# A change to a kernel

A Trainium2 kernel in Tile. Each change is traced through the code before it is run; then its result is given, and at the end why.

## The inputs

From the reference program:

~~~python
D_MODEL = 1024
BATCH = 1
SEQ = 256
DEPTH = 1
HEAD_DIM = 64
MIX_W = D_MODEL // 2
N_BRANCH = 3
POOL_WINDOWS = (2, 4, 8, 16)
POOL_GROUPS = len(POOL_WINDOWS)
POOL_GC = MIX_W // POOL_GROUPS
NSA_HEADS = MIX_W // HEAD_DIM
NSA_KV_GROUPS = 2
NSA_HPG = NSA_HEADS // NSA_KV_GROUPS
CMP_LEN = 32
CMP_STRIDE = 16
CMP_HID = 4 * HEAD_DIM
SEL_LEN = 64
N_SEL = 16
WINDOW = 512
FOX_HEADS = MIX_W // HEAD_DIM
Q_BLOCK = 128
N_EXPERTS = 32
TOP_K = 4
D_FF = D_MODEL
SWIGLU_LIMIT = 7.0
SWIGLU_ALPHA = 1.702
MOE_BLOCK = 256
LN_EPS = 1e-5
NEG_INF = -1e30
SCALE = HEAD_DIM ** -0.5
ALPHA = (2 * DEPTH) ** 0.25
BETA = (8 * DEPTH) ** -0.25
FORGET_BIAS_LO = 1.0
FORGET_BIAS_HI = 6.0
SPLIT_SIZES = (
    MIX_W,
    NSA_HEADS * HEAD_DIM,
    N_BRANCH * 2 * NSA_KV_GROUPS * HEAD_DIM,
    N_BRANCH * NSA_HEADS,
    3 * FOX_HEADS * HEAD_DIM,
    FOX_HEADS,
    N_BRANCH * D_MODEL,
)
SPLIT_IDX = tuple(sum(SPLIT_SIZES[:i + 1]) for i in range(len(SPLIT_SIZES) - 1))
def setup_inputs(seed: int = 0) -> dict:
    key = jax.random.key(seed)
    ks = jax.random.split(key, 24)
    L, D = DEPTH, D_MODEL
    def nrm(k, shape, scale):
        return jax.random.normal(k, shape, jnp.float32) * scale
    b_in = nrm(ks[2], (L, IN_WIDTH), 0.02)
    b_in = b_in.at[:, FOX_F_OFFSET:FOX_F_OFFSET + FOX_HEADS].add(
        jnp.linspace(FORGET_BIAS_LO, FORGET_BIAS_HI, FOX_HEADS))
    return {
        'x': nrm(ks[0], (BATCH, SEQ, D), 1.0),
        'w_in': nrm(ks[1], (L, D, IN_WIDTH), D ** -0.5),
        'b_in': b_in,
        'pool_w': nrm(ks[3], (L, POOL_GROUPS, POOL_GC, POOL_GC), POOL_GC ** -0.5),
        'pool_b': nrm(ks[4], (L, POOL_GROUPS, POOL_GC), 0.02),
        'pool_scale': 1.0 + nrm(ks[5], (L, MIX_W), 0.02),
        'cmp_pos': nrm(ks[6], (L, 2, CMP_LEN, HEAD_DIM), 0.02),
        'cmp_w1': nrm(ks[7], (L, 2, CMP_LEN * HEAD_DIM, CMP_HID), (CMP_LEN * HEAD_DIM) ** -0.5),
        'cmp_b1': nrm(ks[8], (L, 2, CMP_HID), 0.02),
        'cmp_w2': nrm(ks[9], (L, 2, CMP_HID, HEAD_DIM), CMP_HID ** -0.5),
        'cmp_b2': nrm(ks[10], (L, 2, HEAD_DIM), 0.02),
        'w_up': nrm(ks[11], (L, N_BRANCH, MIX_W, D), MIX_W ** -0.5),
        'w_o': nrm(ks[12], (L, D, D), BETA * D ** -0.5),
        'ln1_g': 1.0 + nrm(ks[13], (L, D), 0.02),
        'ln1_b': nrm(ks[14], (L, D), 0.02),
        'router_w': nrm(ks[15], (L, D, N_EXPERTS), D ** -0.5),
        'router_b': nrm(ks[16], (L, N_EXPERTS), 0.01),
        'moe_w1': nrm(ks[17], (L, N_EXPERTS, D, 2 * D_FF), D ** -0.5),
        'moe_b1': nrm(ks[18], (L, N_EXPERTS, 2 * D_FF), 0.02),
        'moe_w2': nrm(ks[19], (L, N_EXPERTS, D_FF, D), BETA * D_FF ** -0.5),
        'moe_b2': nrm(ks[20], (L, N_EXPERTS, D), 0.02),
        'ln2_g': 1.0 + nrm(ks[21], (L, D), 0.02),
        'ln2_b': nrm(ks[22], (L, D), 0.02),
    }
def setup_inputs(seed=0):
    import zlib
    import numpy as np
    out = dict(_drawn_inputs(seed))
    spreads = {}
    factors = {'pool_b': 3.627,
     'pool_scale': 4.145,
     'cmp_pos': 21.538,
     'cmp_b1': 8.0,
     'cmp_b2': 8.0,
     'router_b': 3.544,
     'moe_b1': 8.0,
     'moe_b2': 6.374,
     'ln2_g': 7.588,
     'ln2_b': 7.797}
    for name, (base, spread) in spreads.items():
        noise = np.random.default_rng([zlib.crc32(name.encode()), seed]).standard_normal(out[name].shape)
        drawn = base * np.exp(spread * noise) if base else spread * noise
        out[name] = __import__('jax').numpy.asarray(drawn.astype(out[name].dtype))
    for name, factor in factors.items():
        out[name] = (out[name] * factor).astype(out[name].dtype)
    return out
~~~

## The kernel

This version passes the check below. Parts that the changes do not touch are left out, as marked.

~~~python
from contextlib import ExitStack
import numpy as np
import concourse.bass as bass
import concourse.tile as tile
from concourse import mybir
from concourse.bass import ds
from concourse._compat import with_exitstack
F32 = mybir.dt.float32
F32R = mybir.dt.float32r
BF = mybir.dt.bfloat16
I32 = mybir.dt.int32
U32 = mybir.dt.uint32
AF = mybir.ActivationFunctionType
OP = mybir.AluOpType
AX = mybir.AxisListType
PSUM = bass.MemoryType.PSUM
D = 1024
T = 256
E = 32
FF = 1024
K = 4
SLOTS = 64
ALPHA = 2.0 ** 0.25
EPS = 1e-5
NEG = -1e30
NA = 8
NB = 8
NC = 5
WARM_X = 24, 3, 3, 3, 14
WARM_R = 3, 10, 8
SUMS = 8
MID = 13
LIMIT = 7.0
C_GM = 3360
class Pinned:
    def __init__(self, tc, engine):
        self.tc, self.engine = tc, engine
    def __getattr__(self, name):
        f = getattr(self.engine, name)
        return lambda *a, **k: self.tc.keep_in_program_order(f(*a, **k))
@with_exitstack
def hybrid(ctx: ExitStack, tc: tile.TileContext, A, out, dbg=None):
    nc = tc.nc
    PE, DVE, ACT = Pinned(tc, nc.tensor), Pinned(tc, nc.vector), Pinned(tc, nc.scalar)
    GPS = Pinned(tc, nc.gpsimd)
    A = {n: a[0] for n, a in A.items()}
    def dump(name, src):
        if dbg and name in dbg:
            nc.gpsimd.dma_start(dbg[name], src)
    ring_a = ctx.enter_context(tc.tile_pool(name="ring_a", bufs=NA, side="left"))
    consts = ctx.enter_context(tc.tile_pool(name="consts", bufs=1, side="left"))
# ... lines 52 to 54 left out
    def new_w():
        r = order[turn[0] % len(order)]
        turn[0] += 1
        return rings[r].tile([128, 2048], F32, name="w")
    def load_w(src, k, c):
        v = new_w()[:, :k * c].rearrange("p (k c) -> p k c", k=k)
        i = nc.sync.dma_start(v, src)
        if 'c' in rings:
            tc.keep_in_program_order(i)
        return v
    def split(hi, lo, src, copy=nc.vector.tensor_copy, sub=nc.vector):
        copy(hi, src)
        return sub.tensor_tensor(lo, src, hi.bitcast(F32), op=OP.subtract).ins
    def mm3(p, a, b, first, last, pe=nc.tensor, **kw):
        ah, al = a
        bh, bl = b
        pe.matmul(p, ah, bh, start=first, stop=False, **kw)
        pe.matmul(p, ah, bl, start=False, stop=False, **kw)
        pe.matmul(p, al, bh, start=False, stop=last, **kw)
    ident = consts.tile([128, 128], F32, name="ident")
    ident_b = consts.tile([128, 128], BF, name="ident_b")
    iota_e = consts.tile([128, E], F32, name="iota_e")
    nc.gpsimd.iota(iota_e, pattern=[[1, E]], base=0, channel_multiplier=0,
                   allow_small_or_imprecise_dtypes=True)
    iota_s = consts.tile([128, SLOTS], F32, name="iota_s")
    nc.gpsimd.iota(iota_s, pattern=[[1, SLOTS]], base=1, channel_multiplier=0,
                   allow_small_or_imprecise_dtypes=True)
    before = consts.tile([128, 128], BF, name="before")
    ones_b = consts.tile([128, 128], BF, name="ones_b")
    nc.vector.memset(ones_b, 1.0)
    eps_c = consts.tile([128, 1], F32, name="eps_c")
    nc.vector.memset(eps_c, EPS)
    rws = consts.tile([128, 2, 8, E], F32, name="rws")
    rw, rwg = rws[:, 0], rws[:, 1]
    rb = consts.tile([1, E], F32, name="rb")
    cnts = consts.tile([1, E + 1], I32, name="cnts")
    rbg = cnts[:, :E].bitcast(F32)
    b1T = consts.tile([128, 16, E], F32, name="b1T")
    x1 = consts.tile([128, 2, D], F32, name="x1")
    def statistics(st):
        mv = lp.tile([128, 2], F32, name="bn_mv", bufs=2)
        DVE.bn_aggr(mv, st)
        rs = lp.tile([128, 1], F32, name="rstd", bufs=2)
        ACT.activation(rs, mv[:, 1:2], AF.Sqrt, bias=eps_c, scale=1.0)
        return mv[:, 0:1], rs
    mx = ExitStack()
    lp = ctx.enter_context(tc.tile_pool(name="late", bufs=1, side="right"))
    xp = ctx.enter_context(tc.tile_pool(name="ring_x", bufs=2, side="right", reuse_waits="tile"))
    lw = ExitStack()
    wp = lw.enter_context(tc.tile_pool(name="latew", bufs=1, side="right", reuse_waits="tile"))
    ps = mx.enter_context(tc.tile_pool(name="mixps", bufs=2, space=PSUM))
    ex = ExitStack()
    mp = ex.enter_context(tc.tile_pool(name="early", bufs=1, side="left"))
    mf = ex.enter_context(tc.tile_pool(name="earlyf", bufs=1, side="left"))
    wk = ex.enter_context(tc.tile_pool(name="earlywk", bufs=2, side="left"))
    jp = wk.tile([128, 128], F32, name="jp", tag="pu")
    nc.gpsimd.iota(jp, pattern=[[1, 128]], base=0, channel_multiplier=-1,
                   allow_small_or_imprecise_dtypes=True)
    nc.vector.tensor_scalar(ident, jp, 0.0, None, op0=OP.is_equal)
    nc.vector.tensor_scalar(ident_b, jp, 0.0, None, op0=OP.is_equal)
    nc.vector.tensor_scalar(before, jp, 0.0, None, op0=OP.is_gt)
    def mm_tile(cols=256):
        return ps.tile([128, 512], F32, name="mm", bufs=3)[:, :cols]
# ... lines 118 to 123 left out
    def win(*cols):
        w = new_w().rearrange("p (k c) -> p k c", k=8)
        o = 0
        for c0, c1 in cols:
            nc.sync.dma_start(w[:, :, o:o + c1 - c0], wr[:, :, c0:c1])
            o += c1 - c0
        return w
    rows = mp.tile([128, 128], F32, name="rows")
    nc.vector.memset(rows, 0.0)
    nrow = [0]
    def put_rows(src, n):
        r = nrow[0]
        nc.sync.dma_start(rows[r:r + n, :src.shape[-1]], src)
        nrow[0] += n
        return r
    def seg(a, b):
        return A['b_in'][a:b].rearrange("(r c) -> r c", c=128)
    def win_tile():
        return new_w().rearrange("p (k c) -> p k c", k=8)
    def win_part(w, o, c0):
        nc.sync.dma_start(w[:, :, o:o + 128], wr[:, :, c0:c0 + 128])
    w_cmp, w_kd, w_vd = win_tile(), win_tile(), win_tile()
    wgf = mp.tile([128, 8, 32], F32, name="wgf", tag="s1")
    R_A = put_rows(seg(0, 1792), 14)
    win_part(w_cmp, 0, 1024)
    R_POS = put_rows(A['cmp_pos'].rearrange("v (j l) d -> (v j) (l d)", l=2), 32)
    win_part(w_cmp, 128, 1152)
    nrow[0] = 64
    R_F = put_rows(seg(1816, 2840), 8)
    win_part(w_kd, 0, 1280)
    R_G = put_rows(seg(C_GM, C_GM + 3072), 24)
    win_part(w_kd, 128, 1536)
    R_GF = put_rows(A['b_in'][3352:3360].unsqueeze(0), 1)
# ... lines 157 to 160 left out
    R_PB = put_rows(A['pool_b'], 4)
    R_PS = put_rows(A['pool_scale'].rearrange("(r c) -> r c", c=128), 4)
# ... lines 163 to 165 left out
    R_L = put_rows(A['ln1_g'].rearrange("(r c) -> r c", c=128), 8)
    put_rows(A['ln1_b'].rearrange("(r c) -> r c", c=128), 8)
    bv = mf.tile([128, 768], F32, name="bv")
# ... lines 169 to 172 left out
    jp2 = wk.tile([128, T], F32, name="jp2", tag="u")
    nc.gpsimd.iota(jp2, pattern=[[1, T]], base=0, channel_multiplier=-1,
                   allow_small_or_imprecise_dtypes=True)
    negb = mf.tile([128, 128], BF, name="negb")
    nc.vector.tensor_scalar(negb, jp, 0.0, NEG, op0=OP.is_gt, op1=OP.mult)
    tri = mp.tile([128, T], F32, name="tri")
    nc.vector.tensor_scalar(tri, jp2, 0.0, -1.0, op0=OP.is_ge, op1=OP.mult)
    cval = wk.tile([128, 256], F32, name="cval", tag="u")
    nc.gpsimd.iota(cval, pattern=[[-128, 2], [0, 8], [16, 16]], base=31, channel_multiplier=-1,
                   allow_small_or_imprecise_dtypes=True)
    cneg = mp.tile([128, 256], BF, name="cneg")
    nc.vector.tensor_scalar(cneg, cval, 0.0, NEG, op0=OP.is_gt, op1=OP.mult)
    cok = mp.tile([128, 256], F32, name="cok")
    nc.vector.tensor_scalar(cok, cval, 0.0, None, op0=OP.is_le)
    bval = mp.tile([128, 8], F32, name="bval")
    nc.gpsimd.iota(bval, pattern=[[-16, 8]], base=0, channel_multiplier=1,
                   allow_small_or_imprecise_dtypes=True)
    blk = mp.tile([128, 8], F32, name="blk")
    nc.vector.tensor_scalar(blk, bval, 0.0, None, op0=OP.is_ge)
    blk2 = mp.tile([128, 8], F32, name="blk2")
    nc.vector.tensor_scalar(blk2, bval, 16.0, None, op0=OP.is_lt)
    nc.vector.tensor_tensor(blk, blk, blk2, op=OP.mult)
    cnt = mp.tile([128, 16], F32, name="cnt")
    nc.gpsimd.iota(cnt, pattern=[[1, 16]], base=1, channel_multiplier=0,
                   allow_small_or_imprecise_dtypes=True)
    rcnt = mp.tile([128, 16], F32, name="rcnt")
    nc.vector.reciprocal(rcnt, cnt)
    warm_p = ps.tile([128, 512], F32, name="sc", bufs=2)[:, :128]
    def warm0(n):
        for i in range(n):
            PE.matmul(warm_p, ones_b, ones_b, start=(i == 0), stop=(i == n - 1))
    def split_pair(w, k):
        return [w[:, v].rearrange("p (k c) -> p k c", k=k) for v in range(2)]
    def hi_lo(k):
        return split_pair(wp.tile([128, 2, 1024], F32R, name="ws", bufs=3), k)
    xh = xp.tile([128, 8, T], F32R, name="xh", tag="w")
    xl = xp.tile([128, 8, T], F32R, name="xl", tag="w")
# ... lines 210 to 222 left out
    bc = lp.tile([128, 128], F32, name="bc")
    bch = lp.tile([128, 24], F32, name="bch")
    def turn_rows(h, pe, dve):
        r = slice(h * 64, (h + 1) * 64)
        p = mm_tile(64)
        pe.transpose(p, rows[r], ident[r, r])
        dve.tensor_copy(bc[:, r], p)
    def col(r):
        return bc[:, r:r + 1]
    def fm(w, c0, parts=None, pe=None, p=None):
        hi, lo = parts or hi_lo(8)
        if not parts:
# ... lines 235 to 244 left out
        return p
    def tokmajor(w, c0, n, dst, bias, pe=nc.tensor):
        q = 1024 // n
        parts = []
# ... lines 249 to 258 left out
    hps = ps.tile([128, 256], F32, name="hps", tag="pv", bufs=1)
    kwin = []
    DVE.tensor_tensor(w0[1], w_cmp[:, :, 0:128], w0[0].bitcast(F32), op=OP.subtract)
    w1 = hi_lo(8)
    split(*w1, w_cmp[:, :, 128:256], ACT.copy, DVE)
    cmp_p = [fm(None, 0, w0, PE, ps.tile([128, 512], F32, name="ptp", bufs=2)[:, :256])]
    kd_parts = [None, None]
    def kd_split(br):
        kd_parts[br] = hi_lo(8)
        split(*kd_parts[br], w_kd[:, :, br * 128:(br + 1) * 128], ACT.copy, DVE)
    kd_split(0)
    turn_rows(0, PE, DVE)
    cmp_p.append(fm(None, 0, w1, PE, ps.tile([128, 512], F32, name="ptp", bufs=2)[:, :256]))
    kd_split(1)
    for i in range(2):
        p = cmp_p[i]
        kw = mp.tile([128, 16, 2, 16], F32, name=f"kwin{i}", tag="kv2", bufs=2)
        nc.gpsimd.memset(kw, 0.0)
        for g in range(2):
            k2 = wk.tile([128, T], F32, name="k2", tag="u")
# ... lines 279 to 290 left out
    nc3 = mf.tile([72, T], BF, name="nc3")
    nc.gpsimd.memset(nc3, 0.0)
    kd = []
    for br in range(2):
        p = fm(None, 0, kd_parts[br])
        kt = mp.tile([128, 2, T], F32, name=f"kd{br}")
# ... lines 297 to 304 left out
    gt = mp.tile([128, 2, 24], F32, name="gt")
    lf = mp.tile([128, 2, 8], F32, name="lf")
    wgh = mp.tile([128, 8, 32], F32R, name="wgh")
    wgl = mp.tile([128, 8, 32], F32R, name="wgl")
# ... lines 309 to 312 left out
    zT = mp.tile([32, T], F32, name="zT")
    nc.scalar.activation(zT, p, AF.Identity, bias=bc[:32, R_GF:R_GF + 1], scale=1.0)
    vd = mp.tile([128, 2, 2, 128], F32, name="vd")
# ... lines 316 to 320 left out
    z = mp.tile([128, 2, 32], F32, name="z")
# ... lines 322 to 325 left out
    a = mp.tile([128, 2, 8], F32, name="fabs")
# ... lines 327 to 330 left out
    for _ in tok:
        pass
    def cmp_load(j2):
        return [load_w(A['cmp_w1'][i].rearrange("(j p) h -> p j h", p=128)[:, j2 * 8:(j2 + 1) * 8, :], 8, 256)
                for i in range(2)]
    def cmp_mm(ws, j2):
        for j in range(8):
            for i in range(2):
                jj = j2 * 8 + j
                o = jj % 2 * 64 + i * 32
                nc.tensor.matmul(hps[o:o + 32, :], kwin[i][:, jj], ws[i][:, j, :], start=(jj < 2), stop=(jj > 13))
    qn = mp.tile([128, 4, T], F32, name="qn")
# ... lines 343 to 350 left out
    nr = wk.tile([40, T], F32, name="nr", tag="u")
# ... lines 352 to 355 left out
    ys = {}
    def y_tiles(n):
        ys[n] = split_pair(wp.tile([128, 2, 1024], F32R, name="ys", bufs=2), 4)
        return ys[n]
    nc.sync.dma_start(bv[:, 256:768], A['b_in'][2840:3352].partition_broadcast(128))
    cb1 = mp.tile([64, 256], F32, name="cb1")
    for i in range(2):
        nc.sync.dma_start(cb1[i * 32:(i + 1) * 32, :], A['cmp_b1'][i].partition_broadcast(32))
    cw2 = mp.tile([128, 2, 2, 64], F32, name="cw2")
    for i in range(2):
        nc.sync.dma_start(cw2[:, i], A['cmp_w2'][i].rearrange("(k p) d -> p k d", p=128))
    cb2 = mp.tile([128, 64], F32, name="cb2")
# ... lines 368 to 371 left out
    pw = mp.tile([128, 4, 128], F32, name="pw")
    nc.sync.dma_start(pw, A['pool_w'].rearrange("g c d -> c g d"))
    y_tiles(0)
    gate = [wp.tile([128, T], F32, name=f"gate{j}") for j in range(8)]
    mg = [wp.tile([128, T], F32, name=f"mg{j}") for j in range(8)]
    qf = mf.tile([128, 4, T], F32, name="qf")
    kf = mf.tile([128, 4, T], F32, name="kf")
    vf = mf.tile([128, 2, 512], F32, name="vf")
# ... lines 380 to 394 left out
    def pool_units():
        yh, yl = ys[0]
        sums = []
        for gi in range(4):
# ... lines 399 to 401 left out
            u = wk.tile([128, T], F32, name="pu", bufs=2)
            nc.scalar.activation(u, p, AF.Identity, bias=col(R_A + gi), scale=1.0)
            s = u
            for lv in range(gi + 1):
                sh = 1 << lv
                s2 = wk.tile([128, T], F32, name="us", bufs=4)
# ... lines 408 to 420 left out
    def pool_out(gi, s, yh, yl):
        p = mm_tile(256)
        nc.tensor.matmul(p, pw[:, gi, :], s, start=True, stop=True)
        yf = wk.tile([128, T], F32, name="yf", tag="u")
        nc.vector.tensor_scalar(yf, p, col(R_PB + gi), col(R_PS + gi), op0=OP.add, op1=OP.mult)
        split(yh[:, gi], yl[:, gi], yf)
    def gate_units(n):
        for c in range(4):
            w = win((C_GM + n * 1024 + c * 256, C_GM + n * 1024 + (c + 1) * 256))
            for i in range(2):
                p = fm(w, i * 128)
                j = c * 2 + i
                nc.scalar.activation(gate[j], p, AF.Tanh, bias=bch[:, n * 8 + j:n * 8 + j + 1], scale=0.5)
                if pending:
                    pending.pop()()
                yield
    def load_up(n, h):
        return load_w(A['w_up'][n].rearrange("(k p) d -> p k d", p=128)[:, :, h * 512:(h + 1) * 512], 4, 512)
# ... lines 439 to 460 left out
    def stream_b():
        yield from fox_units()
        yield from pool_units()
        yield from gate_units(0)
        yield from up_units(0)
        done.append(0)
        yield from gate_units(1)
    def cmp_steps():
        hb = wk.tile([64, 256], F32, name="hb", tag="u")
        hu = wk.tile([64, 256], F32, name="hu", tag="pu")
# ... lines 471 to 473 left out
        h3 = wk.tile([64, 256], F32, name="h3", tag="u")
# ... lines 475 to 480 left out
        w2k = mp.tile([128, 2, 2, 64], F32, name="w2k", tag="s1")
# ... lines 482 to 487 left out
        hT = mp.tile([128, 2, 64], F32, name="hT")
# ... lines 489 to 491 left out
        hv = mp.tile([128, 2, 2, 4, 16], F32, name="hv")
# ... lines 493 to 501 left out
        kcb = mp.tile([128, 2, 2, 16], F32, name="kcb")
        nc.vector.memset(kcb, 0.0)
        for hp in range(2):
# ... lines 505 to 507 left out
        vcs = mp.tile([128, 64], F32, name="vcs")
# ... lines 509 to 514 left out
        sp = ps.tile([128, 512], F32, name="sc", bufs=2)[:, :256]
# ... lines 516 to 521 left out
        cm = mp.tile([128, 16], F32, name="cm")
        nc.vector.tensor_reduce(cm, sp3, axis=AX.X, op=OP.max)
        cp = mp.tile([128, 16, 16], F32, name="cp")
        nc.vector.tensor_tensor(cp, sp3, cm.unsqueeze(2).to_broadcast([128, 16, 16]), op=OP.subtract)
        nc.scalar.activation(cp, cp, AF.Exp, scale=0.125)
        cs = mp.tile([128, 16], F32, name="cs")
        nc.vector.tensor_reduce(cs, cp, axis=AX.X, op=OP.add)
# ... lines 529 to 532 left out
        nc.gpsimd.tensor_tensor(cp, cp, cs.unsqueeze(2).to_broadcast([128, 16, 16]), op=OP.mult)
# ... lines 534 to 539 left out
    vcb = mp.tile([128, 8, 64], F32, name="vcb", tag="kv2", bufs=2)
    ptc = mp.tile([128, T], F32, name="ptc")
    gt4 = gt.rearrange("p t (h b) -> p t h b", b=3)
    COLS = (slice(0, 128), slice(128, 384))
    def score(q, kk, gates, fox):
        S = [ps.tile([128, 512], F32, name="sc", bufs=2) for _ in range(2)]
        P = [wk.tile([128, 384], F32, name="P", bufs=4) for _ in range(2)]
# ... lines 547 to 551 left out
        for hp in range(2):
# ... lines 553 to 559 left out
        nm = wk.tile([128, 2, 2], F32, name="nmx", bufs=4)
        sm = wk.tile([128, 2, 2], F32, name="smx", bufs=4)
        for hp in range(2):
# ... lines 563 to 565 left out
        for hp in range(2):
# ... lines 567 to 572 left out
        for hp in range(2):
# ... lines 574 to 579 left out
    def turn_p(P):
        PT = []
        for hp in range(2):
            tp = ps.tile([128, 512], F32, name="ptp", bufs=2)[:, :384]
            for b in range(3):
                nc.tensor.transpose(tp[:, b * 128:(b + 1) * 128], P[hp][:, b * 128:(b + 1) * 128], ident)
            pt = wk.tile([128, 384], F32, name="PT", bufs=2)
            nc.scalar.copy(pt, tp)
            PT.append(pt)
        return PT
    def pv(yps, PT, vv, first):
        for t in range(2):
            for hp in range(2):
                nc.tensor.matmul(yps[hp * 64:(hp + 1) * 64, t * 128:], vv(t, hp), PT[hp][:, 256 * t:256 + 128 * t],
                                 start=(first and t == 0), stop=False, skip_group_check=True)
    def stream_a():
# ... lines 596 to 604 left out
        def sc(job):
            n, i, br = job
            if n == 1:
                return score(qn[:, i], kd[br][:, i // 2], gt4[:, :, 2 * i:2 * i + 2, br + 1], None)
            return score(qf[:, i], kf[:, i], None, 2 * i)
        P = sc(jobs[0])
        yield
        yield
        for m, (n, i, br) in enumerate(jobs):
            Pn = sc(jobs[m + 1]) if m + 1 < len(jobs) else None
            yield
            PT = turn_p(P)
            yield
            if br == 0:
                yps = ps.tile([128, T], F32, name="yps", tag="pv", bufs=1)
# ... lines 620 to 633 left out
            P = Pn
    sel8 = mf.tile([72, 8], BF, name="sel8")
# ... lines 636 to 639 left out
    def units(n):
        for _ in range(n):
            next(b)
# ... lines 643 to 647 left out
    for _ in stream_a():
        next(b, None)
    ex.close()
    for v in 'bd':
        rings[v] = ctx.enter_context(tc.tile_pool(name=f"ring_{v}", bufs=NB // 2, side="left", reuse_waits="tile"))
    turn[0] = 0
    order[:] = ['b'] * 4 + ['a'] * 4 + ['d'] * 4 + ['a'] * (NA - 4)
    for _ in b:
        pass
    for _ in up_units(1):
        pass
    for _ in gate_units(2):
# ... lines 660 to 668 left out
    for dt in up_units(2, wu):
        mgh.append(wp.tile([128, T], F32R, name="mgh", tag=f"gate{dt}"))
        mgl.append(wp.tile([128, T], F32R, name="mgl", tag=f"mg{dt - 1}") if dt else
                   lp.tile([128, 1024], F32R, name="mgl", tag="ext")[:, :T])
        nc.scalar.mul(mgh[dt], mg[dt], 0.5)
        nc.vector.scalar_tensor_tensor(mgl[dt], mg[dt], 0.5, mgh[dt].bitcast(F32), op0=OP.mult, op1=OP.subtract)
    wos = {}
    def wo_split(k, copy, sub):
        wos[k] = [v.rearrange("p k c -> p (k c)") for v in (y_tiles(3) if k in (0, 1, 4, 5) else hi_lo(1))]
        split(*wos[k], wo[k // 2][:, k % 2], copy, sub)
    def wo_mm(p, t, k, h, first, last, pe=nc.tensor, part=slice(0, 512)):
        s = slice(t * 128, (t + 1) * 128)
        hs = slice(h * 512 + part.start, h * 512 + part.stop)
        mm3(p[h][:, part], (mgh[k][:, s], mgl[k][:, s]), [v[:, hs] for v in wos[k]], first, last, pe, skip_group_check=True)
    stats1 = [lp.tile([128, 4, 6], F32, name=f"stats{t}") for t in range(2)]
    def residual(p, t, h, part=slice(0, 512)):
        c = x1[:, t, h * 512 + part.start:h * 512 + part.stop]
        DVE.scalar_tensor_tensor(c, c, ALPHA, p[h][:, part], op0=OP.mult, op1=OP.add)
    def bn1(t, h, q):
        c = h * 2 + q
        DVE.bn_stats(stats1[t][:, c, :], x1[:, t, c * 256:(c + 1) * 256])
    def center(t, h, s):
        v = x1[:, t, h * 512:(h + 1) * 512]
        DVE.tensor_scalar(v, v, s[0], s[1], op0=OP.subtract, op1=OP.mult)
    def gain(t, h, v, eng=DVE):
        c = slice(h * 512, (h + 1) * 512)
        x = x1[:, t, c]
        eng.tensor_tensor(x, x, gb[:, v, c], op=(OP.mult, OP.add)[v])
    def norm1(t, h, s):
        c = slice(h * 512, (h + 1) * 512)
        v = x1[:, t, c]
        DVE.scalar_tensor_tensor(v, v, s[0], gb[:, 0, c], op0=OP.subtract, op1=OP.mult)
        DVE.scalar_tensor_tensor(v, v, s[1], gb[:, 1, c], op0=OP.mult, op1=OP.add)
    p0 = [mm_tile(512) for _ in range(2)]
    p1 = [ps.tile([128, 512], F32, name="sc", bufs=2) for _ in range(2)]
    for k in range(8):
        wo_split(k, nc.scalar.copy, nc.gpsimd if k in (0, 2) else nc.vector)
# ... lines 706 to 710 left out
    ext = lp.tile([128, 1024], F32, name="ext")
    G = lp.tile([128, 2, E], F32, name="G")
    M = lp.tile([128, 2, E], BF, name="M")
    rk = lp.tile([128, 2, E], F32, name="rk")
    tops, hots = [], []
    def turn_x1(t, p, kq):
        for j in range(4):
            k = kq * 4 + j
            PE.transpose(p[:, j * 128:(j + 1) * 128], x1[:, t, k * 128:(k + 1) * 128], ident)
    def logits(p, xT, kq, w, b):
        for k in range(kq * 4, kq * 4 + 4):
            PE.matmul(p, xT[:, k], w[:, k, :], start=(k == 0), stop=False)
        if kq:
            PE.matmul(p, ident[0:1, 0:1].to_broadcast([1, 128]), b, start=False, stop=True)
    def choose(p, t):
        top = lp.tile([128, 8], F32, name="top", bufs=2)
        DVE.max(top, p)
        ix = lp.tile([128, 8], U32, name="ix", bufs=2)
        DVE.max_index(ix, top, p)
        tops.append(top)
        return ix
    def chosen(ix, t):
        oh = lp.tile([128, K, E], F32, name="oh", bufs=2)
        DVE.tensor_tensor(oh, iota_e[:, None, :].to_broadcast([128, K, E]),
                          ix[:, :K].unsqueeze(2).to_broadcast([128, K, E]), op=OP.is_equal)
        with nc.allow_low_precision("zeros and ones"):
            DVE.tensor_reduce(M[:, t, :], oh.rearrange("p k e -> p e k"), axis=AX.X, op=OP.add)
        hots.append(oh)
    def rank(p, t):
        PE.matmul(p, before, M[:, t], start=True, stop=(t == 0))
        if t:
            PE.matmul(p, ones_b, M[:, 0], start=False, stop=True)
        return p
    def ranked(p, t):
        DVE.scalar_tensor_tensor(rk[:, t], p, 1.0, M[:, t], op0=OP.add, op1=OP.mult)
    S = ext[:, 768:1024].rearrange("p (t x s) -> p t x s", t=2, x=2)
    def slots(src, ts, dve=nc.vector):
        n = src.shape[-1]
        sh = [128, ts.stop - ts.start, n, SLOTS]
        return dve.tensor_tensor(S[:, ts, :n], src.unsqueeze(3).to_broadcast(sh),
                                 iota_s[:, None, None, :].to_broadcast(sh), op=OP.is_equal).ins
    def gather(p, t, ks, n, pe=nc.tensor):
        c = n * SLOTS
        for j, k in enumerate(ks):
            i = pe.matmul(p[:, j * c:(j + 1) * c], x1[:, t, k * 128:(k + 1) * 128],
                          S[:, t, :n].rearrange("p x s -> p (x s)"),
                          start=(t == 0 and j == 0), stop=(t == 1 and k == ks[-1]), skip_group_check=True)
        return i.ins
    ACT.activation(lp.tile([128, 1], F32, name="sq0"), eps_c, AF.Sqrt)
# ... lines 760 to 788 left out
    late2 = ctx.enter_context(tc.tile_pool(name="late2", bufs=1, side="right", reuse_waits="tile"))
    t2, t1 = [late2.tile([128, 2048], F32, name=v) for v in ("t2", "t1")]
    ring_c = ctx.enter_context(tc.tile_pool(name="ring_c", bufs=NC, side="right", reuse_waits="tile"))
# ... lines 792 to 798 left out
    ps = ctx.enter_context(tc.tile_pool(name="moeps", bufs=1, space=PSUM, reuse_waits="tile"))
    def u_tile():
        return ps.tile([128, 512], F32, name="u", bufs=2)
    def acc_tile(t, h):
        return ps.tile([128, 512], F32, name=f"acc{t}{h}")
    def h_tile(c):
        return ps.tile([128, 512], F32, name=f"h{c}")
    def warm(n):
        for i in range(n):
            PE.matmul(acc[0][0][:, :128], ones_b, ones_b, start=(i == 0), stop=(i == n - 1))
    acc = [[acc_tile(0, h) for h in range(2)], None]
# ... lines 810 to 813 left out
    ident_a = lp.tile([128, 128], F32, name="ident_a")
    nc.gpsimd.tensor_scalar(ident_a, ident, ALPHA, None, op0=OP.mult)
    def residuals():
        for t in range(2):
            for h in range(2):
                PE.matmul(acc[t][h], ident_a, x1[:, t, h * 512:(h + 1) * 512], start=False, stop=False,
                                 skip_group_check=True)
# ... lines 821 to 834 left out
    xg = [t2[:, b * 512:(b + 1) * 512].rearrange("p (k s) -> p k s", k=8) for b in range(2)]
    xg.append(rws.rearrange("p v k e -> p (v k e)").rearrange("p (k s) -> p k s", k=8))
    HALF = [range(h * 4, h * 4 + 4) for h in range(2)]
    def spread(e, h, p, copy):
        for x in range(2):
            i = copy(xg[(e + x) % 3][:, h * 4:h * 4 + 4], p.rearrange("p (k x s) -> p k x s", k=4, x=2)[:, :, x])
        return i.ins
# ... lines 842 to 864 left out
    dump('rk', rk)
    last_dve = slots(rk[:, 1:2, 0:2], slice(1, 2), DVE)
    for c in range(2):
        last_pe = gather(pg[c], 1, HALF[c], 2, PE)
        last_act = spread(0, c, pg[c], ACT.copy)
    hs = t1[:, :1024]
    hT = t1[:, 1024:].rearrange("p (j h s) -> p j h s", j=8, h=2)
    wblk = t1[:, 1024:1536]
    a_main = t2[:, 1024:1536].rearrange("p (j s) -> p j s", j=8)
    ys = t2[:, 1536:]
    rows2 = lp.tile([16, 128], F32, name="rows2")
    for v, name in enumerate(('ln2_g', 'ln2_b')):
        tc.keep_in_program_order(nc.sync.dma_start(rows2[v * 8:(v + 1) * 8], A[name].rearrange("(r c) -> r c", c=128)))
    w1v = A['moe_w1'].rearrange("e (k p) f -> e p k f", p=128)
    w2v = A['moe_w2'].rearrange("e (q p r) d -> e p q r d", p=128, r=2)
    def pair(v, j):
        return v[:, j // 2 * 256:(j // 2 + 1) * 256].rearrange("p (c r) -> p r c", r=2)[:, j % 2]
    def gates_and_counts():
        for t in range(2):
            top, oh = tops[t], hots[t]
            nm = lp.tile([128, 1], F32, name="rnm", bufs=2)
            nc.vector.tensor_scalar(nm, top[:, 0:1], -1.0, None, op0=OP.mult)
            ge = lp.tile([128, K], F32, name="ge", bufs=2)
            gs = lp.tile([128, 1], F32, name="gs", bufs=2)
# ... lines 889 to 898 left out
        nc.vector.tensor_reduce(cnts[:, E:], p, axis=AX.X, op=OP.max)
    def find(e, h, p):
        for t in range(2):
            gather(p, t, HALF[h], 2, PE)
        spread(e, h, p, nc.scalar.copy)
    def find_one(src, dst):
        slots(src, slice(0, 2))
        p = u_tile()
        for t in range(2):
            gather(p, t, range(8), 1)
        nc.scalar.copy(dst, p.rearrange("p (k s) -> p k s", k=8))
    SG = ext[:, 512:768].rearrange("p (t d s) -> p t d s", t=2, d=2)
    def weigh(gsrc, x):
        for t in range(2):
            nc.gpsimd.tensor_tensor(SG[:, t], S[:, t, x:x + 1].to_broadcast([128, 2, SLOTS]),
                                    gsrc[:, t].unsqueeze(2).to_broadcast([128, 2, SLOTS]), op=OP.mult)
    def turn_slots(buf, p):
        gT = ext[:, buf * T:(buf + 1) * T]
        for t in range(2):
            PE.transpose(p[:, t * 128:(t + 1) * 128], SG[:, t].rearrange("p d s -> p (d s)"), ident)
        nc.scalar.copy(gT, p[:, :T])
        return gT
    def gemm1(xg, w1):
        hp = [h_tile(c) for c in range(2)]
        for k, c, half in w1.order:
            PE.matmul(hp[c][half * 64:(half + 1) * 64], xg[:, k],
                             w1(k, half * 2 + c), start=(k == 0), stop=(k == 7), skip_group_check=True)
        nc.scalar.copy(hs[:, :512], hp[0])
        nc.vector.tensor_copy(hs[:, 512:], hp[1])
    class Weights:
        def __init__(self, e, one=False):
            self.e, self.one = e, one
            self.order = ([(k, c, half) for c in range(2) for half in range(2) for k in range(8)] if one else
                          [(k, c, half) for k in range(8) for c in range(2) for half in range(2)])
        def block(self, name, k, c):
            cs = slice(c * 512, (c + 1) * 512)
            if name == 'moe_w1':
                src = A[name][ds(self.e, 1), k * 128:(k + 1) * 128, cs]
            else:
                src = w2v[ds(self.e, 1), :, k // 2, k % 2, cs]
            nc.sync.dma_start(wblk, src.rearrange("e p f -> p (e f)"))
            return wblk
    class First(Weights):
        def load(self):
            self.w = [load_w(w1v[self.e][:, k:k + 1, :], 1, 2048) for k in range(8)]
            return self
        def __call__(self, k, c):
            if self.one:
                return self.block('moe_w1', k, c)
            return self.w[k][:, 0, c * 512:(c + 1) * 512]
    class Second(Weights):
        def load(self):
            self.w = [load_w(w2v[self.e][:, q], 2, 1024) for q in range(4)]
            return self
        def __call__(self, k, c):
            if self.one:
                return self.block('moe_w2', k, c)
            return self.w[k // 2][:, k % 2, c * 512:(c + 1) * 512]
    def act_steps(bias, a, g=None, banks=None):
        bv = bias.rearrange("p (h j) -> p j h", h=2)
        pieces = [slice(q * 4, (q + 1) * 4) for q in range(2)]
        js = slice(0, 8)
        if g is not None:
            js = slice(2 * g, 2 * g + 2)
            pieces = [js]
        for i, piece in enumerate(pieces):
            n = piece.stop - piece.start
            p = (banks[i] if banks else u_tile())[:, :n * 128]
            for j in range(n):
                PE.transpose(p[:, j * 128:(j + 1) * 128], pair(hs, piece.start + j), ident)
            nc.vector.tensor_tensor(hT[:, piece], p.rearrange("p (j h s) -> p j h s", j=n, h=2),
                                    bv[:, piece, :].unsqueeze(3).to_broadcast([128, n, 2, SLOTS]), op=OP.add)
        yield
        gate, up = hT[:, js, 0, :], hT[:, js, 1, :]
        nc.vector.tensor_scalar(gate, gate, LIMIT, None, op0=OP.min)
        sg = hs[:, js.start * 128:js.start * 128 + (js.stop - js.start) * 64].rearrange("p (j s) -> p j s", s=64)
        nc.scalar.activation(sg, gate, AF.Sigmoid, scale=1.702)
        nc.vector.tensor_scalar(up, up, LIMIT, -LIMIT, op0=OP.min, op1=OP.max)
        nc.vector.tensor_tensor(sg, sg, gate, op=OP.mult)
        nc.vector.scalar_tensor_tensor(a[:, js], up, 1.0, sg, op0=OP.add, op1=OP.mult)
    def act(*args, **kw):
        for _ in act_steps(*args, **kw):
            pass
        return args[1]
    def gemm2(a, w2):
        yp = u_tile()
        for k, c, half in w2.order:
            if c == 0:
                PE.matmul(yp[half * 64:(half + 1) * 64, :], a[:, k], w2(k, half),
                                 start=(k == 0), stop=(k == 7), skip_group_check=True)
        nc.scalar.copy(ys, yp)
    def scatter(gT, first=False):
        for t in range(2):
            for half in range(2):
                r = slice(half * 64, (half + 1) * 64)
                PE.matmul(acc[t][half], gT[r, t * 128:(t + 1) * 128], ys[r, :],
                                 start=first, stop=False,
                                 skip_group_check=True)
    def gated_biases(b2r):
        p = u_tile()[:E, :T]
        for t in range(2):
            PE.transpose(p[:, t * 128:(t + 1) * 128], G[:, t, :], ident)
        GT = lp.tile([E, T], F32, name="GT")
        nc.vector.tensor_copy(GT, p)
        for t in range(2):
            for h in range(2):
                PE.matmul(acc[t][h], GT[:, t * 128:(t + 1) * 128], b2r[:, h * 512:(h + 1) * 512],
                                 start=False, stop=False, skip_group_check=True)
    def overflow():
        most = nc.values_load(cnts[0:1, E:E + 1], min_val=0, max_val=T)
        with tc.If(most > SLOTS):
            with tc.For_i(0, E, 1) as ei:
                ce = nc.values_load(cnts[0:1, ds(ei, 1)], min_val=0, max_val=T)
                with tc.If(ce > SLOTS):
                    be = lp.tile([128, 16], F32, name="be")
                    nc.vector.tensor_copy(be.unsqueeze(2), b1T[:, :, ds(ei, 1)])
                    gev = lp.tile([128, 2, 1], F32, name="gev")
                    nc.vector.tensor_copy(gev, G[:, :, ds(ei, 1)])
                    rke = lp.tile([128, 2, 1], F32, name="rke")
                    nc.vector.tensor_copy(rke, rk[:, :, ds(ei, 1)])
                    for _ in range(1, T // SLOTS):
                        nc.vector.tensor_scalar(rke, rke, float(SLOTS), None, op0=OP.subtract)
                        find_one(rke, xg[0])
                        weigh(gev, 0)
                        gT = turn_slots(0, u_tile())
                        gemm1(xg[0], First(ei, True))
                        a = act(be, xg[1])
                        gemm2(a, Second(ei, True))
                        scatter(gT)
            slots(rk[:, :, MID + 1:MID + 3], slice(0, 2))
            for h in range(2):
                find(MID + 1, h, u_tile())
    def norm_rows():
        gb2 = new_w().rearrange("p (r c) -> p r c", c=128)
        for q in range(4):
            p = u_tile()
            for j in range(4):
                r = q * 4 + j
                nc.tensor.matmul(p[:, j * 128:(j + 1) * 128], ident[:16, r:r + 1].to_broadcast([16, 128]), rows2,
                                 start=(j == 0), stop=(j == 3), skip_group_check=True)
            nc.scalar.copy(gb2[:, q * 4:(q + 1) * 4], p.rearrange("p (j c) -> p j c", j=4))
        return [gb2[:, i * 8:(i + 1) * 8].rearrange("p r c -> p (r c)") for i in range(2)]
    def gates(e):
        return G[:, :, e:e + 1]
    prev = gT = late = None
    for e in range(E - 1):
        buf, odd = e % 2, e % 2 == 1
        if e == E - 3:
            g2, b2 = norm_rows()
        w1 = First(e).load()
        if 0 < e < E - 2:
            w2 = Second(e - 1).load()
        if e == SUMS:
            b2r = new_w()[:E, :D]
            nc.sync.dma_start(b2r, A['moe_b2'])
        if e:
            weigh(gates(e), buf)
            if odd:
                slots(rk[:, :, e + 1:e + 3], slice(0, 2))
        gemm1(xg[e % 3], w1)
        if e == 0:
            p = u_tile()
            for c in range(4):
                PE.transpose(p[:, c * 128:(c + 1) * 128], pair(b1r, c), ident)
# ... lines 1063 to 1069 left out
        elif e < E - 2:
# ... lines 1071 to 1092 left out
            if e == E - 3:
                scatter(*late)
                gemm2(a, Second(e).load())
        else:
            a = act(b1T[:, :, e], a_main)
            scatter(prev[1])
            gT = turn_slots(buf, u_tile())
            weigh(gates(E - 1), 1)
            gTn = turn_slots(1 - buf, u_tile())
            gemm2(a, Second(e).load())
        prev = (a, gT)
        if e == MID:
            scatter(*late)
            late = None
            overflow()
    banks = [h_tile(c) for c in range(2)]
    for g in range(4):
        hp = banks[g % 2][:, g // 2 * 256:(g // 2 + 1) * 256]
        for k2 in range(2):
            w = new_w().rearrange("p (k h c) -> p k h c", k=4, h=2)
            for h in range(2):
                nc.sync.dma_start(w[:, :, h], w1v[E - 1][:, k2 * 4:(k2 + 1) * 4, h * FF + g * 256:h * FF + (g + 1) * 256])
            for k in range(4):
                for h in range(2):
                    PE.matmul(hp[h * 64:(h + 1) * 64], xg[(E - 1) % 3][:, k2 * 4 + k], w[:, k, h],
                              start=(k2 == k == 0 and g < 2), stop=(k2 == 1 and k == 3), skip_group_check=True)
            if k2 == 0:
                if g:
                    act(b1T[:, :, E - 1], a_main, g - 1)
                else:
                    scatter(prev[1])
        nc.scalar.copy(hs[:, g * 256:(g + 1) * 256], hp)
    act(b1T[:, :, E - 1], a_main, 3)
    a, gT = a_main, gTn
    st = [lp.tile([128, 8, 6], F32, name=f"st{t}") for t in range(2)]
    cuts = [0, 256, 512, 768, 896, 1024]
    def add_columns(c0, c1):
        b = c0 // 512
        cb = slice(c0 % 512, c0 % 512 + c1 - c0)
        for t in range(2):
            PE.matmul(acc[t][b][:, cb], gT[:, t * 128:(t + 1) * 128], ys[:, cb], start=False, stop=True,
                      skip_group_check=True)
        for q in range(c0 // 128, c1 // 128):
            for t in range(2):
                nc.vector.bn_stats(st[t][:, q], acc[t][b][:, q % 4 * 128:(q % 4 + 1) * 128])
    before_last = None
    for c0, c1 in zip(cuts, cuts[1:]):
        w = new_w()[:, :8 * (c1 - c0)].rearrange("p (k c) -> p k c", k=8)
        for r in range(2):
            nc.sync.dma_start(w[:, r::2], w2v[E - 1][:, :, r, c0:c1])
        yp = u_tile()[:, :c1 - c0]
        for k in range(4):
            for h in range(2):
                PE.matmul(yp[h * 64:(h + 1) * 64], a[:, h * 4 + k], w[:, h * 4 + k],
                          start=(k == 0), stop=(k == 3), skip_group_check=True)
        nc.scalar.copy(ys[:, c0 % 512:c0 % 512 + c1 - c0], yp)
        if before_last:
            add_columns(*before_last)
        before_last = (c0, c1)
    add_columns(*before_last)
    ov = out[0].rearrange("(t p) d -> p t d", p=128)
    stats = [statistics(st[t]) for t in range(2)]
    nm = lp.tile([128, 1], F32, name="nm")
    def norm2(t, h, tail=None):
        (mu, rs), c = stats[t], slice(h * 512, (h + 1) * 512)
        d = x1[:, t, c]
        out_q = nc.sync
# ... lines 1160 to 1169 left out
    def scales():
        for _, rs in stats:
            DVE.reciprocal(rs, rs)
        DVE.scalar_tensor_tensor(nm, stats[0][0], -1.0, stats[0][1], op0=OP.mult, op1=OP.mult)
# ... lines 1174 to 1177 left out
_INS = ['x', 'w_in', 'b_in', 'pool_w', 'pool_b', 'pool_scale', 'cmp_pos', 'cmp_w1', 'cmp_b1', 'cmp_w2', 'cmp_b2',
        'w_up', 'w_o', 'ln1_g', 'ln1_b', 'router_w', 'router_b', 'moe_w1', 'moe_b1', 'moe_w2', 'moe_b2',
        'ln2_g', 'ln2_b']
_OUTS = [((1, T, D), 'float32')]
def kernel(**inputs):
# ... lines 1183 to 1186 left out
    for name in _INS:
        a = np.ascontiguousarray(inputs[name])
        arrays[f"in_{name}_dram"] = a
        args[name] = nc.dram_tensor(f"in_{name}_dram", a.shape, mybir.dt.from_np(a.dtype), kind="ExternalInput").ap()
    o = nc.dram_tensor("out_0_dram", _OUTS[0][0], F32, kind="ExternalOutput").ap()
# ... lines 1192 to 1196 left out
~~~

## The check

Each version is built for the chip and then run in the instruction-level simulator with its race detector on. The run must end, and the outputs must be finite and agree with the reference within bounds. A version can fail by a data race, a semaphore race, a deadlock, NaN or inf, wrong values, a read of memory that it has not written, or a refusal by the build. The simulator fills memory that was never written with NaN and refuses most reads of bytes that still belong to an earlier tile. Tile gives a tile its slot at its first write; tiles of one tag take their slots in the order in which the code first writes them, while other ready work may be reordered; a deadlock over slots is found when the kernel is built.

## Change 1, to the kernel above

~~~diff
--- before.py
+++ after.py
@@ -29,7 +29,6 @@
 WARM_X = 24, 3, 3, 3, 14
 WARM_R = 3, 10, 8
 SUMS = 8
-MID = 13
 LIMIT = 7.0
 C_GM = 3360
 class Pinned:
@@ -912,10 +911,13 @@
         for t in range(2):
             nc.gpsimd.tensor_tensor(SG[:, t], S[:, t, x:x + 1].to_broadcast([128, 2, SLOTS]),
                                     gsrc[:, t].unsqueeze(2).to_broadcast([128, 2, SLOTS]), op=OP.mult)
-    def turn_slots(buf, p):
+    def weigh_last(gsrc):
+        for x in range(2):
+            nc.gpsimd.tensor_tensor(S[:, :, x], S[:, :, 1], gsrc.to_broadcast([128, 2, SLOTS]), op=OP.mult)
+    def turn_slots(buf, p, src=SG):
         gT = ext[:, buf * T:(buf + 1) * T]
         for t in range(2):
-            PE.transpose(p[:, t * 128:(t + 1) * 128], SG[:, t].rearrange("p d s -> p (d s)"), ident)
+            PE.transpose(p[:, t * 128:(t + 1) * 128], src[:, t].rearrange("p d s -> p (d s)"), ident)
         nc.scalar.copy(gT, p[:, :T])
         return gT
     def gemm1(xg, w1):
@@ -954,12 +956,41 @@
             if self.one:
                 return self.block('moe_w2', k, c)
             return self.w[k // 2][:, k % 2, c * 512:(c + 1) * 512]
+    class Last:
+        def load(self):
+            self.w1 = [load_w(w1v[E - 1][:, k:k + 1, :], 1, 2048) for k in range(6)]
+            for c in range(2):
+                w = new_w().rearrange("p (k h c) -> p k h c", k=2, h=2)
+                for h in range(2):
+                    self.start(w[:, :, h], w1v[E - 1][:, 6:, h * FF + c * 512:h * FF + (c + 1) * 512])
+                self.w1.append(w)
+            self.w2 = [load_w(w2v[E - 1][:, q], 2, 1024) for q in range(2)]
+            for c in range(2):
+                w = new_w().rearrange("p (k c) -> p k c", k=4)
+                for q in range(2):
+                    self.start(w[:, 2 * q:2 * q + 2], w2v[E - 1][:, 2 + q, :, c * 512:(c + 1) * 512])
+                self.w2.append(w)
+            return self
+        @staticmethod
+        def start(*a):
+            tc.keep_in_program_order(nc.sync.dma_start(*a))
+        def first(self, hp, k, c):
+            for h in range(2):
+                w = self.w1[k][:, 0, (h * 2 + c) * 512:(h * 2 + c + 1) * 512] if k < 6 else self.w1[6 + c][:, k - 6, h]
+                PE.matmul(hp[c][h * 64:(h + 1) * 64], xg[(E - 1) % 3][:, k], w,
+                          start=(k == 0), stop=(k == 7), skip_group_check=True)
+        def second(self, yp, j, c):
+            for h in range(2):
+                w = (self.w2[j // 2][:, j % 2, c * 512 + h * 256:c * 512 + (h + 1) * 256] if j < 4 else
+                     self.w2[2 + c][:, j - 4, h * 256:(h + 1) * 256])
+                PE.matmul(yp[c][h * 64:(h + 1) * 64, :256], a_main[:, j], w,
+                          start=(j == 0), stop=(j == 7), skip_group_check=True)
     def act_steps(bias, a, g=None, banks=None):
         bv = bias.rearrange("p (h j) -> p j h", h=2)
         pieces = [slice(q * 4, (q + 1) * 4) for q in range(2)]
         js = slice(0, 8)
         if g is not None:
-            js = slice(2 * g, 2 * g + 2)
+            js = slice(4 * g, 4 * g + 4)
             pieces = [js]
         for i, piece in enumerate(pieces):
             n = piece.stop - piece.start
@@ -1020,14 +1051,11 @@
                         nc.vector.tensor_scalar(rke, rke, float(SLOTS), None, op0=OP.subtract)
                         find_one(rke, xg[0])
                         weigh(gev, 0)
-                        gT = turn_slots(0, u_tile())
+                        gT = turn_slots(2, u_tile())
                         gemm1(xg[0], First(ei, True))
-                        a = act(be, xg[1])
+                        a = act(be, xg[2])
                         gemm2(a, Second(ei, True))
                         scatter(gT)
-            slots(rk[:, :, MID + 1:MID + 3], slice(0, 2))
-            for h in range(2):
-                find(MID + 1, h, u_tile())
     def norm_rows():
         gb2 = new_w().rearrange("p (r c) -> p r c", c=128)
         for q in range(4):
@@ -1053,6 +1081,8 @@
             nc.sync.dma_start(b2r, A['moe_b2'])
         if e:
             weigh(gates(e), buf)
+            if e == E - 2:
+                weigh_last(gates(E - 1))
             if odd:
                 slots(rk[:, :, e + 1:e + 3], slice(0, 2))
         gemm1(xg[e % 3], w1)
@@ -1094,62 +1124,56 @@
                 scatter(*late)
                 gemm2(a, Second(e).load())
         else:
+            gT = turn_slots(buf, u_tile())
+            gTn = turn_slots(1 - buf, u_tile(), S)
+            scatter(prev[1])
             a = act(b1T[:, :, e], a_main)
+            w2 = Second(e).load()
+            last = Last().load()
+            overflow()
+            gemm2(a, w2)
+        prev = (a, gT)
+    banks = [h_tile(c) for c in range(2)]
+    for k in range(6):
+        for c in range(2):
+            last.first(banks, k, c)
+        if k == 1:
             scatter(prev[1])
-            gT = turn_slots(buf, u_tile())
-            weigh(gates(E - 1), 1)
-            gTn = turn_slots(1 - buf, u_tile())
-            gemm2(a, Second(e).load())
-        prev = (a, gT)
-        if e == MID:
-            scatter(*late)
-            late = None
-            overflow()
-    banks = [h_tile(c) for c in range(2)]
-    for g in range(4):
-        hp = banks[g % 2][:, g // 2 * 256:(g // 2 + 1) * 256]
-        for k2 in range(2):
-            w = new_w().rearrange("p (k h c) -> p k h c", k=4, h=2)
-            for h in range(2):
-                nc.sync.dma_start(w[:, :, h], w1v[E - 1][:, k2 * 4:(k2 + 1) * 4, h * FF + g * 256:h * FF + (g + 1) * 256])
-            for k in range(4):
-                for h in range(2):
-                    PE.matmul(hp[h * 64:(h + 1) * 64], xg[(E - 1) % 3][:, k2 * 4 + k], w[:, k, h],
-                              start=(k2 == k == 0 and g < 2), stop=(k2 == 1 and k == 3), skip_group_check=True)
-            if k2 == 0:
-                if g:
-                    act(b1T[:, :, E - 1], a_main, g - 1)
-                else:
-                    scatter(prev[1])
-        nc.scalar.copy(hs[:, g * 256:(g + 1) * 256], hp)
-    act(b1T[:, :, E - 1], a_main, 3)
-    a, gT = a_main, gTn
-    st = [lp.tile([128, 8, 6], F32, name=f"st{t}") for t in range(2)]
-    cuts = [0, 256, 512, 768, 896, 1024]
-    def add_columns(c0, c1):
-        b = c0 // 512
-        cb = slice(c0 % 512, c0 % 512 + c1 - c0)
-        for t in range(2):
-            PE.matmul(acc[t][b][:, cb], gT[:, t * 128:(t + 1) * 128], ys[:, cb], start=False, stop=True,
-                      skip_group_check=True)
-        for q in range(c0 // 128, c1 // 128):
-            for t in range(2):
-                nc.vector.bn_stats(st[t][:, q], acc[t][b][:, q % 4 * 128:(q % 4 + 1) * 128])
-    before_last = None
-    for c0, c1 in zip(cuts, cuts[1:]):
-        w = new_w()[:, :8 * (c1 - c0)].rearrange("p (k c) -> p k c", k=8)
-        for r in range(2):
-            nc.sync.dma_start(w[:, r::2], w2v[E - 1][:, :, r, c0:c1])
-        yp = u_tile()[:, :c1 - c0]
-        for k in range(4):
-            for h in range(2):
-                PE.matmul(yp[h * 64:(h + 1) * 64], a[:, h * 4 + k], w[:, h * 4 + k],
-                          start=(k == 0), stop=(k == 3), skip_group_check=True)
-        nc.scalar.copy(ys[:, c0 % 512:c0 % 512 + c1 - c0], yp)
-        if before_last:
-            add_columns(*before_last)
-        before_last = (c0, c1)
-    add_columns(*before_last)
+    for c in range(2):
+        for k in (6, 7):
+            last.first(banks, k, c)
+        if c:
+            nc.vector.tensor_copy(hs[:, 512:], banks[1])
+        else:
+            nc.scalar.copy(hs[:, :512], banks[0])
+    steps = [act_steps(b1T[:, :, E - 1], a_main, c) for c in range(2)]
+    for c in range(2):
+        next(steps[c])
+        for _ in steps[c]:
+            pass
+    gT = gTn
+    yp = [h_tile(c) for c in range(2)]
+    for c in range(2):
+        for j in range(4):
+            last.second(yp, j, c)
+    st = [lp.tile([128, 2, 6], F32, name=f"st{t}") for t in range(2)]
+    def add_columns(c):
+        for t, h in ((0, 0), (1, 1), (0, 1), (1, 0)):
+            r, cs = slice(h * 64, (h + 1) * 64), slice(h * 256, (h + 1) * 256)
+            PE.matmul(acc[t][c][:, cs], gT[r, t * 128:(t + 1) * 128], ys[r, c * 256:(c + 1) * 256],
+                      start=False, stop=True, skip_group_check=True)
+        for t in range(2):
+            nc.vector.bn_stats(st[t][:, c], acc[t][c])
+    for j in range(4, 8):
+        last.second(yp, j, 0)
+    nc.scalar.copy(ys[:, :256], yp[0][:, :256])
+    for j in (4, 5):
+        last.second(yp, j, 1)
+    add_columns(0)
+    for j in (6, 7):
+        last.second(yp, j, 1)
+    nc.scalar.copy(ys[:, 256:], yp[1][:, :256])
+    add_columns(1)
     ov = out[0].rearrange("(t p) d -> p t d", p=128)
     stats = [statistics(st[t]) for t in range(2)]
     nm = lp.tile([128, 1], F32, name="nm")
~~~

### Trace

1. Hunks in order.
 - `MID` goes.
 - `weigh_last` writes both x halves of `S`. `turn_slots` gains `src`.
 - `Last` takes 12 ring tiles, with `first` and `second` matmuls for expert 31.
 - `act_steps` with `g` now covers 4 chunks, not 2.
 - `overflow` uses gT buffer 2 and `xg[2]`, and drops its re-find.
 - At e=30 `weigh_last` is called after `weigh`.
 - The e=30 branch is reordered. The tail uses banks h0 and h1 twice, `ys` in quarter layout, and `st` of [128,2,6].

2. `weigh_last`: is `S[:, :, 1]` expert 31 at that point? At e=29 (odd) `slots(rk[:, :, e + 1:e + 3], slice(0, 2))` gives x=0 to expert 30 and x=1 to 31. At e=30 `weigh(gates(e), buf)` has buf=0 and reads x=0 first. Then x=0 is overwritten from x=1, and x=1 is multiplied in place. `gates(E-1)` is [128,2,1], broadcast to [128,2,64], which matches `S[:, :, x]`. The operands are in SBUF, on GpSimd. Both halves end up holding expert 31's gated one-hot; `S` is not refilled at e=30 because 30 is even.

3. `Last.first` layout. For k<6, columns (h*2+c)*512 of a 2048-wide row match `First.__call__` with half*2+c. For k=6,7, tile 6+c is [128,2,2,512], filled from `h * FF + c * 512`, the same columns. The outputs are `hp[c][h*64:...]`, start at k=0, stop at k=7. The left operand is `xg[31 % 3]` = `xg[1]`. Overflow now writes `xg[0]` (expert 30, already consumed by `gemm1`) and `xg[2]` (expert 29), so `xg[1]` survives.

4. `act_steps` with g=0: js=0..3, and the transposes read hs columns 0:512. `sg` is `hs[:, 0:256]`, written afterwards. g=1: js=4..7, reads 512:1024, `sg` is `hs[:, 512:768]`. The pieces are disjoint, and `n * 128` = 512 columns fills one u bank.

5. `Last.second`: yp[c] half h holds output columns c*512+h*256. For j<4 the slice of `w2[j//2]` says so directly; for j≥4 the tile 2+c, chunk j-4, sub-columns h*256 says the same. `add_columns` then uses `gT[r]` with `ys[r, c*256:...]` into `acc[t][c][:, h*256:...]`. Both 64-row halves of `gTn` carry expert 31, from step 2, so this sums correctly. Each bank gets all 512 columns before `bn_stats`, and two 512-wide records replace eight.
 Two row tiles write one bank: acc[0][c] gets h=0 first and h=1 third. The Trainium skill's TensorE page says matmuls start and end in program order. Between those two stands (1,1), on the same row tile as the third, so the third streams behind it. Nothing printed shows a conflict.

6. Banks: acc takes 4, u takes 2, h0 and h1 take 2, eight in all. `yp` reuses h0 and h1 after the copies into `hs` released the first pair, and those copies depend on nothing later. This does not stall.

7. Ring slots: 4 tiles of `Second(30)`, 12 of `Last` and the held `gb2` are live at `overflow`, 17 in total. The pools printed are a=8, b=4, d=4, c=5, x=2, or 23. The order over the rings after ring_c is in the lines left out, so whether one small ring is asked for too many cannot be settled here.

8. Buffer 2 in overflow: `gT = ext[:, 512:768]`, exactly the bytes of `SG`. Does the copy destroy its source? Both transposes read `SG` into `p` first, then `nc.scalar.copy(gT, p[:, :T])`. The next `weigh` rewrites `SG` after `scatter` has read it, an order Tile tracks through `ext`. So buffer 0 (expert 30) and buffer 1 (expert 31) are kept over the overflow. `ys` and `hs` are also reused there, but the scatter of expert 29 stands before it and `gemm2(a, w2)` after it.

9. The e=30 branch. Before, the order was `scatter(prev[1])`, then `turn_slots(buf, ...)`, then `turn_slots(1 - buf, ...)`. Now:
 `gT = turn_slots(buf, u_tile())`
 `gTn = turn_slots(1 - buf, u_tile(), S)`
 `scatter(prev[1])`
 Who owns the bytes of `prev[1]`? It is the gT left by e=29, set by `prev = (a, gT)`, and `turn_slots` returns a view of `ext[:, buf * T:(buf + 1) * T]`, not a fresh tile. With buf=0 at e=30, the first call writes `ext[:, 0:256]` and the second `ext[:, 256:512]`. At e=29 buf is 1, so its gT is expected at `ext[:, 256:512]`.

10. Could the assignment at e=29, which is in lines left out, place it elsewhere? Buffers 0 and 1 are both overwritten before the scatter, so either choice loses. Buffer 2 is `SG`, rewritten by `weigh(gates(30), 0)` at the start of e=30, before the scatter in the old order too. Buffer 3 is `S`, which must still hold expert 31 for the old `weigh(gates(E - 1), 1)`. Thus only 0 or 1 can have worked, and both are clobbered now.

11. Does scheduling rescue it? The scatter is written after the two ScalarE copies and reads bytes they write, so Tile records read-after-write and makes the matmuls wait for the copies. The order is deterministic and race-free, only with the wrong data. `ys` at that moment holds expert 29's rows, from `gemm2(a, Second(e).load())` at e=29. With buffer 1 these rows are added to the tokens of expert 31, by expert 31's gates; expert 29's own tokens lose their contribution.

12. Size: roughly T*K/E = 32 tokens per expert, so about 32 rows lose an expert output and about 32 rows receive a foreign one. `gTn` itself is right for the tail, and `gT` of expert 30 in buffer 0 is read at k==1 intact. Values stay finite: every byte read was written.

13. Weighing. The clobbered `prev[1]` occurs on every schedule and is visible in the output after normalisation. A ring deadlock at build (step 7), or a hidden use of `MID`, would be met earlier but is only possible, with no printed line showing it. The forecast is a run that ends with finite but wrong values.

Verdict before the run: it gives wrong values (chance of passing: 5 in 100).

### Result

The version failed with a data race.

~~~text
PsumBankConflict: PSUM bank conflict (core 0): PE WRITE(acc00_3279) and the earlier PE WRITE(acc00_3279) both use PSUM bank 0, partitions 0-31, and nothing orders them: the earlier instruction is PE instruction #4457 and engine PE is only synchronized with PE instructions through #4452. PSUM collision: two Tensor Engine matmuls from different row tiles (stationary operands at SBUF partitions 0 and 64, tiling mode 64x128) write the same PSUM bank quadrant (partitions 0-127 and 0-127) without ordering. The PE array runs different row tiles of one tiling mode concurrently; on trn2 this is NRT error 1004 (PSUM_COLLISION) at 4 or more fp32 columns per matmul and silently wrong sums at 1-2 columns.
Prior Instruction I-7703 :  PE Matmult wait:S[Activation_49]>=428 out=[dt.float32@acc00_3279_set:[[512, 128], [1, 256]]] in=[dt.float32@t2_3271_set+1536:[[2048, 64], [1, 256]], dt.float32@ext_3200_set+256:[[1024, 64], [1, 128]]] start_tensor_calc=False stop_tensor_calc=True tile_size=(64, 128) tile_position=(0, 0) 
Current Instruction I-7705 :  PE Matmult out=[dt.float32@acc00_3279_set+256:[[512, 128], [1, 256]]] in=[dt.float32@t2_3271_set+132608:[[2048, 64], [1, 256]], dt.float32@ext_3200_set+65792:[[1024, 64], [1, 128]]] start_tensor_calc=False stop_tensor_calc=True tile_size=(64, 128) tile_position=(64, 0)  update:S[PE_49]+=7
~~~

## Trying a fix

I-7703 (`tile_position=(0, 0)`, columns from 0) and I-7705 (`(64, 0)`, columns from 256) are `add_columns(0)`'s pairs (0, 0) and (0, 1): disjoint columns, one bank, `acc00`, two row tiles. PE is synchronized only through #4452, before prior #4457. Step 5 wrongly took queue order for enough. The slip is the quarter layout of `Last.second`, with `gT[r]` against `ys[r, ...]`. The repair must leave one row tile per bank. Summing even chunks in rows 0-63 and odd in 64-127 permits one 128-row matmul, as `gTn` repeats expert 31 in both halves; this keeps loads and 512-wide statistics. Reordering the pairs would leave the conflict. Separately, steps 9 to 11 found `prev[1]` overwritten; its `scatter` moves ahead of both `turn_slots` calls.

~~~diff
--- before.py
+++ after.py
@@ -981,9 +981,8 @@
                           start=(k == 0), stop=(k == 7), skip_group_check=True)
         def second(self, yp, j, c):
-            for h in range(2):
-                w = (self.w2[j // 2][:, j % 2, c * 512 + h * 256:c * 512 + (h + 1) * 256] if j < 4 else
-                     self.w2[2 + c][:, j - 4, h * 256:(h + 1) * 256])
-                PE.matmul(yp[c][h * 64:(h + 1) * 64, :256], a_main[:, j], w,
-                          start=(j == 0), stop=(j == 7), skip_group_check=True)
+            h = j % 2
+            w = self.w2[j // 2][:, j % 2, c * 512:(c + 1) * 512] if j < 4 else self.w2[2 + c][:, j - 4]
+            PE.matmul(yp[c][h * 64:(h + 1) * 64], a_main[:, j], w,
+                      start=(j < 2), stop=(j > 5), skip_group_check=True)
     def act_steps(bias, a, g=None, banks=None):
         bv = bias.rearrange("p (h j) -> p j h", h=2)
@@ -1125,7 +1124,7 @@
                 gemm2(a, Second(e).load())
         else:
+            scatter(prev[1])
             gT = turn_slots(buf, u_tile())
             gTn = turn_slots(1 - buf, u_tile(), S)
-            scatter(prev[1])
             a = act(b1T[:, :, e], a_main)
             w2 = Second(e).load()
@@ -1159,7 +1158,6 @@
     st = [lp.tile([128, 2, 6], F32, name=f"st{t}") for t in range(2)]
     def add_columns(c):
-        for t, h in ((0, 0), (1, 1), (0, 1), (1, 0)):
-            r, cs = slice(h * 64, (h + 1) * 64), slice(h * 256, (h + 1) * 256)
-            PE.matmul(acc[t][c][:, cs], gT[r, t * 128:(t + 1) * 128], ys[r, c * 256:(c + 1) * 256],
+        for t in range(2):
+            PE.matmul(acc[t][c], gT[:, t * 128:(t + 1) * 128], ys,
                       start=False, stop=True, skip_group_check=True)
         for t in range(2):
@@ -1167,5 +1165,5 @@
     for j in range(4, 8):
         last.second(yp, j, 0)
-    nc.scalar.copy(ys[:, :256], yp[0][:, :256])
+    nc.scalar.copy(ys, yp[0])
     for j in (4, 5):
         last.second(yp, j, 1)
@@ -1173,5 +1171,5 @@
     for j in (6, 7):
         last.second(yp, j, 1)
-    nc.scalar.copy(ys[:, 256:], yp[1][:, :256])
+    nc.scalar.copy(ys, yp[1])
     add_columns(1)
     ov = out[0].rearrange("(t p) d -> p t d", p=128)
~~~

Each `acc` bank now gets one 128-row matmul per `add_columns`, so no second row tile meets it. Both calls share all 512 columns of `ys`; the second copy follows `add_columns(0)` in the code, so Tile makes it wait. Starts at j=0 and j=1 lie in different quadrants. The moved scatter reads expert 29's own gates. Left-out lines and the later `overflow` may still hide a fault, and 512-wide `bn_stats` is new, but the failing run had already been built. Chance of passing: 83 in 100.

The patched version passed the check.

The pass confirms that the patch cures the race; it was not run on a chip. Moving `scatter` was not tested alone. "The repair must leave one row tile per bank" is too strong: a wait between the two writes would also order them. With the full-width `ys`, its second copy waits for the matmuls of `add_columns(0)`. The printed `scatter` calls need no mending.

## Why change 1 failed

The message and the Trainium skill's PSUM page give the rule: different row tiles may not write one bank at the same time, and software must order them; disjoint columns do not help. Before the change, `add_columns` used all 128 rows.

On a chip (not run) the hazard is documented as error 1004. Whether the write (1,1) placed between spaces the pair enough is not settled there, so harm is unclear.

The trace in hindsight. Step 5 found the exact pair and closed it wrongly: "the third streams behind it. Nothing printed shows a conflict." It assumed that queueing behind (1,1) also puts (0,1) behind (0,0). But (1,1) is on row tile 64 and (0,0) on row tile 0; the Trainium skill's TensorE page has such tiles running concurrently, about 4 ns apart in start. Ordered starts and ends do not keep two write streams apart. Printed `scatter` showed one safe form, one `half` per bank.

Steps 9 to 11 named a second fault, the overwritten `prev[1]`, and they hold: buffers 0 and 1 were both rewritten before the scatter. The assignment of `gT` at e=29 is in lines left out, so this rests on step 10's elimination of the other buffers. The patched version puts `scatter(prev[1])` before both calls, so it lacks the fault; the effect on values was never run alone. Step 13 put that fault first and left out the pair of step 5, so its forecast of a run that ends with wrong values missed the data race. The ring deadlock it called possible did not occur.

To carry over. When matmuls use fewer than all 128 rows, list the row tile, the PSUM bank and the output quadrants of each: two row tiles of one tiling mode that write the same quadrant of one bank need more than queue order, even with disjoint columns or another matmul between them.
